# A change to a kernel

A Trainium2 kernel in Tile for eight cores. Each change is traced through the code before it is run; then its result is given, and at the end why.

## The inputs

From the reference program:

~~~python
D_MODEL = 1024
BATCH = 1
SEQ = 256
DEPTH = 2
GRID_W = 64
HEAD_DIM = 64
ATTN_HEADS = 8
ATTN_KV_HEADS = 2
ATTN_WIDTH = ATTN_HEADS * HEAD_DIM
KV_WIDTH = ATTN_KV_HEADS * HEAD_DIM
HY_HEADS = 4
HY_WIDTH = HY_HEADS * HEAD_DIM
HY_ORDER = 2
FN_GROUPS = 4
FN_WIDTH = FN_GROUPS * HEAD_DIM
D_MIX = ATTN_WIDTH + HY_WIDTH + FN_WIDTH
HY_PROJ = (HY_ORDER + 1) * HY_WIDTH
IN_COLS = ATTN_WIDTH + 2 * KV_WIDTH + HY_PROJ + FN_WIDTH
Q_BLOCK = 128
ROPE_THETA = 10000.0
SHORT_CONV = 3
HY_BANDS = 8
HY_POS_FEATS = 1 + 2 * HY_BANDS
HY_FILTER_WIDTH = 64
HY_FILTERS = HY_ORDER * 2 * HY_WIDTH
HY_FAST_DECAY_PCT = 0.3
HY_SLOW_DECAY_PCT = 1.5
HY_DECAY_TARGET = 1e-2
PEER_KEYS = 128
PEER_EXPERTS = PEER_KEYS * PEER_KEYS
PEER_HEADS = 8
PEER_DK = 256
PEER_TOPK = 16
PEER_TOKEN_BLOCK = 128
EPS = 1e-6
kernel_name = 'hybrid_attn_hyena_fnet_peer_encoder'
~~~

The reference program's inputs, by name, type and shape, before any split over the cores:

~~~text
x: bfloat16 [1, 256, 1024]
norm1_g: bfloat16 [2, 1024]
w_in: bfloat16 [2, 1024, 1792]
q_norm_g: bfloat16 [2, 64]
k_norm_g: bfloat16 [2, 64]
hy_conv_w: bfloat16 [2, 3, 768]
hy_conv_b: bfloat16 [2, 768]
hy_w1: bfloat16 [2, 17, 64]
hy_b1: bfloat16 [2, 64]
hy_freq1: bfloat16 [2, 64]
hy_w2: bfloat16 [2, 64, 64]
hy_b2: bfloat16 [2, 64]
hy_freq2: bfloat16 [2, 64]
hy_w3: bfloat16 [2, 64, 1024]
hy_bias: bfloat16 [2, 2, 256]
fn_w: bfloat16 [2, 4, 64, 64]
fn_b: bfloat16 [2, 256]
mix_norm_g: bfloat16 [2, 1024]
w_out: bfloat16 [2, 1024, 1024]
norm2_g: bfloat16 [2, 1024]
peer_w_query: bfloat16 [2, 1024, 2048]
peer_sub_keys: bfloat16 [2, 2, 8, 128, 128]
peer_u: bfloat16 [2, 16384, 1024]
peer_v: bfloat16 [2, 16384, 1024]
final_g: bfloat16 [1024]
~~~

## The kernel

This version passes the check below. Parts that the changes do not touch are left out, as marked.

~~~python
import math
import numpy as np
import ml_dtypes
import concourse.bass as bass
from concourse import mybir
from concourse.kernels.custom_comms.mesh import tile_mesh_allgather_device, tile_mesh_alltoall_device
BF = mybir.dt.bfloat16
F32 = mybir.dt.float32
U16 = mybir.dt.uint16
OP = mybir.AluOpType
AF = mybir.ActivationFunctionType
AX = mybir.AxisListType
G8 = [list(range(8))]
EPS = 1e-6
ALL = ("core_a", "core_b", "hbm")
def input_shard_spec():
    return {
        "peer_u": (None, ALL, None),
        "peer_v": (None, ALL, None),
        "w_out": (None, None, ALL),
        "peer_w_query": (None, None, ALL),
        "peer_sub_keys": (None, None, ALL, None, None),
        "fn_w": (None, ("core_a", "core_b"), None, "hbm"),
        "fn_b": (None, ALL),
        "hy_bias": (None, None, ALL),
    }
def consts():
# ... lines 28 to 44 left out
    e2 = np.zeros((128, 128)); e2[0, 127] = 1
    iota = np.tile(np.arange(128)[None], (128, 1))
    gi = np.zeros((128, 4)); gi[:64, 0] = 1 / 512; gi[:64, 1] = 1 / 512; gi[64:96, 2] = 1 / 256; gi[96:, 3] = 1 / 256
    on = np.ones((128, 128))
# ... lines 49 to 52 left out
    col = np.tile(np.arange(64), 4).astype(np.float64)
# ... lines 54 to 67 left out
def kernel(tc, ins, outs):
    nc = tc.nc
    C = {k: nc.inline_tensor(v, name="cst_" + k) for k, v in consts().items()}
    pid = nc.sync.partition_id()
    pools = []
    def pool(name, bufs=1, **kw):
        p = tc.tile_pool(name=name, bufs=bufs, **kw)
        pools.append(p)
        return p.__enter__()
# ... lines 77 to 83 left out
    def acc(shape, dt=F32):
        cnt[0] += 1
        return ps.tile(shape, dt, tag="acc", bufs=4, name=f"acc{cnt[0]}")
    def trp(shape, dt=BF, tag="tr"):
        cnt[0] += 1
        return ps.tile(shape, dt, tag=tag, bufs=2, name=f"{tag}{cnt[0]}")
    def st(shape, dt, tag, bufs=1, p=None):
        cnt[0] += 1
        return (p or sp).tile(shape, dt, tag=tag, bufs=bufs, name=f"{tag}_{cnt[0]}")
    V, S, T, GP = nc.vector, nc.scalar, nc.tensor, nc.gpsimd
# ... lines 94 to 96 left out
    SLOW = dict(allow_slow_non_contiguous=True)
    W = [dict() for _ in range(2)]
    x_in = ins["x"][0]
    xt = st([128, 2, 1024], BF, "stg", 2)
# ... lines 101 to 104 left out
    mats = cp.tile([128, 900], BF, name="mats")
# ... lines 106 to 109 left out
    w1f = cp.tile([17, 2, 64], F32, name="w1f")
    w1 = cp.tile([17, 2, 64], BF, name="w1")
    dma2(out=w1[:], in_=ins["hy_w1"].rearrange("l k c -> k l c"))
    zt = cp.tile([17, 256], F32, name="zt")
    dma2(out=zt[:], in_=C["z"][:, :])
    bb = cp.tile([128, 4], BF, name="bb")
    for i, n in enumerate(("hy_b1", "hy_freq1", "hy_b2", "hy_freq2")):
        dma3(out=bb[:, i:i + 1], in_=ins[n].rearrange("l k -> (l k)").unsqueeze(1), **SLOW)
    w2 = cp.tile([128, 64], BF, name="w2")
    dma3(out=w2[:], in_=ins["hy_w2"].rearrange("l k c -> (l k) c"))
    w2f = cp.tile([128, 128], F32, name="w2f")
    GP.memset(w2f[:], 0.0)
    def wp_win(l):
        W[l]["win"] = wp.tile([128, 8, 352], BF, name=f"win{l}")
        return W[l]["win"]
    def load_win(l, q1, p1, q2, p2):
        w = W[l]
        wi = ins["w_in"][l].rearrange("(k p) c -> p k c", p=128)
        win = w.get("win") or wp_win(l)
        q1(out=win[:, :, 0:64], in_=wi[:, :, bass.ds(p1 * 64, 64)])
        q2(out=win[:, :, 64:128], in_=wi[:, :, bass.ds(512 + (p2 // 4) * 64, 64)])
        q1(out=win[:, :, 128:192], in_=wi[:, :, bass.ds(640 + (p1 // 4) * 64, 64)])
        for j in range(3):
            q, pp = ((q2, p2), (q1, p1), (q2, p2))[j]
            q(out=win[:, :, 192 + 32 * j:224 + 32 * j], in_=wi[:, :, bass.ds(768 + 256 * j + pp * 32, 32)])
        q1(out=win[:, :, 288:352], in_=wi[:, :, bass.ds(1536 + (p1 // 2) * 64, 64)])
    load_win(0, dma, pid, dma, pid)
    qkg = cp.tile([128, 2, 2, 64], BF, name="qkg")
    dma(out=qkg[:, :, 0], in_=ins["q_norm_g"][:, :].partition_broadcast(128))
    dma(out=qkg[:, :, 1], in_=ins["k_norm_g"][:, :].partition_broadcast(128))
    ropet = cp.tile([128, 256], F32, name="ropet")
    dma(out=ropet[:], in_=C["rope"][:, :])
    decay = cp.tile([128, 2, 32], F32, name="decay")
    dma(out=decay[:], in_=C["decay"][:, :, bass.ds(pid * 32, 32)])
    w3 = cp.tile([128, 4, 32], BF, name="w3")
    dma(out=w3[:], in_=ins["hy_w3"].rearrange("l k (o c) -> (l k) o c", o=4)[:, :, bass.ds(pid * 32, 32)])
    hb = cp.tile([128, 2, 64], BF, name="hb")
    dma(out=hb[:], in_=ins["hy_bias"].rearrange("l o c -> l (o c)").partition_broadcast(128))
    cw = cp.tile([128, 2, 3, 3, 32], BF, name="cw")
# ... lines 149 to 151 left out
    NU = 5
    OB = 2
    def load_u0(k):
        u = st([128, 2, 1024], BF, "u", NU, up)
        dma(out=u[:], in_=ins["peer_u"][0, 256 * k:256 * k + 256].rearrange("(i p) d -> p i d", p=128))
        W[0].setdefault("u", []).append(u)
    load_u0(0)
    dft = cp.tile([128, 3, 2, 2, 256], BF, name="dft")
    dma(out=dft[:].rearrange("p a b c f -> p (a b c f)"), in_=C["dft"][:, :])
    FW, IV, FL = dft[:, 0], dft[:, 1], dft[:, 2]
    load_u0(1)
    xo = cp.tile([128, 2, 128], BF, name="xo")
    dma(out=xo[:], in_=x_in[:, bass.ds(pid * 128, 128)].rearrange("(t p) d -> p t d", p=128))
    cb = cp.tile([1, 2, 3, 32], BF, name="cb")
    dma(out=cb[:], in_=ins["hy_conv_b"].rearrange("l (a c) -> l a c", a=3)[:, :, bass.ds(pid * 32, 32)].unsqueeze(0))
    dd = cp.tile([64, 128], BF, name="dd")
    dma3(out=dd[:], in_=C["dd"][:, :])
    fnw = cp.tile([64, 2, 32], BF, name="fnw")
    dma3(out=fnw[:], in_=ins["fn_w"].rearrange("l o k c -> k (l o) c"))
    colb = cp.tile([128, 4], BF, name="colb")
# ... lines 172 to 177 left out
    col = cp.tile([128, 4], F32, name="col")
    grow = cp.tile([128, 4, 128], BF, name="grow")
# ... lines 180 to 182 left out
    sel = cp.tile([128, 16], BF, name="sel")
    dma(out=sel[:], in_=C["mats"][:, bass.ds(pid * 16, 16)])
    def load_mid(l, after=None):
        w = W[l]
        wo = ins["w_out"][l]
        w["wout"] = wt = wp.tile([128, 8, 128], BF, name=f"wout{l}")
        if after is not None:
            hold(wt[0:1, 0, 0:1], after)
            hold(wt[64:65, 0, 0:1], after)
            hold(wt[96:97, 0, 0:1], after)
        dma(out=wt[0:64], in_=wo[0:512].rearrange("(s p) c -> p s c", p=64))
        dma(out=wt[64:96], in_=wo[512:768].rearrange("(s p) c -> p s c", p=32))
        dma(out=wt[96:128], in_=wo[768:1024].rearrange("(s p) c -> p s c", p=32))
        w["wq"] = wq = st([128, 8, 256], BF, "wq")
        dma(out=wq[:], in_=ins["peer_w_query"][l].rearrange("(k p) c -> p k c", p=128))
        w["keys"] = kt = wp.tile([128, 2, 128], BF, name=f"keys{l}")
        dma(out=kt[:], in_=ins["peer_sub_keys"][l, :, 0].rearrange("a k d -> k a d"))
    turn = [0]
    class Exchange:
        def __init__(self, *outs):
            turn[0] ^= 1
            self.cm = tc.collective(replica_groups=G8, shared_outs=list(outs), sems=len(outs), stream="ab"[turn[0]])
            self.cc = self.cm.__enter__()
            self.sems = list(self.cc.sems)
            self.left = len(outs)
        def send(self, out, src, wait=True, **kw):
            sem = self.sems.pop(0)
            self.cc.remote_dma_broadcast_einops(out, src, remote_sem=sem, **kw)
            w = lambda: self.cc.wait_inc(sem, 16, acquire=[out])
            return w() if wait else w
        def gather(self, out, src, pat="R p f -> S p R f", wait=True):
            return self.send(out, src, wait, repeat=pat)
        def swap(self, out, src):
            self.send(out, src, rearrange="R P S F -> S P R F")
        def close(self):
            self.cm.__exit__(None, None, None)
    def hold(dst, src, eng=None):
        (eng or GP).tensor_copy(dst, src)
    def load_u(l, ks, after=None, eng=None):
        W[l].setdefault("u", [])
        for k in ks:
            u = st([128, 2, 1024], BF, "u", NU, up)
            if after is not None:
                hold(u[0:1, 0, 0:1], after, eng)
            dma(out=u[:], in_=ins["peer_u"][l, 256 * k:256 * k + 256].rearrange("(i p) d -> p i d", p=128))
            W[l]["u"].append(u)
    def load_v(l, ks, after=None):
        W[l].setdefault("v", [])
        for k in ks:
            v = st([128, 4, 1024], BF, "v", 4, vp)
            if after is not None:
                hold(v[0:1, 0, 0:1], after)
            dma(out=v[:], in_=ins["peer_v"][l, 512 * k:512 * k + 512].rearrange("(i p) d -> p i d", p=128))
            W[l]["v"].append(v)
    nhalf = cp.tile([128, 16], F32, name="nhalf")
    GP.memset(nhalf[:], -0.5)
    def rsq(dst, src, n):
        GP.tensor_tensor(dst, src, nhalf[:, 0:n], OP.pow)
    def prep_small():
        tcs = cp.tile([128, 2, 2, 4, 64], F32, name="tcs")
# ... lines 243 to 253 left out
    def prep_cd():
        a = trp([64, 2, 2, 32], F32, "uu")
        for l in range(2):
            for i in range(2):
                T.matmul(a[:, l, i], dd[:, 64 * i:64 * i + 64], fnw[:, l], start=True, stop=True)
        cdw = cp.tile([64, 2, 64], BF, name="cdw")
        V.tensor_copy(cdw[:], a[:].rearrange("p l a c -> p l (a c)"))
        return cdw
    spec = {}
    def prep_filter():
# ... lines 264 to 269 left out
        GP.tensor_scalar(bbf[:, 3:4], bbf[:, 3:4], 0.5 / math.pi, None, OP.mult)
        def sine(out, pre, b, f):
            u = st([128, 256], F32, "hs", 2)
            V.tensor_scalar(u[:], pre, bbf[:, b:b + 1], bbf[:, f:f + 1], OP.add, OP.mult)
            k = st([128, 256], F32, "hs", 2)
            V.tensor_scalar(k[:], u[:], 12582912.0, 12582912.0, OP.add, OP.subtract)
            V.tensor_tensor(u[:], u[:], k[:], OP.subtract)
            S.activation(out, u[:], AF.Sin, scale=6.283185)
# ... lines 278 to 298 left out
        S.activation(sq[:], h3[:].rearrange("p t l a b c -> p t (l a b c)"), AF.Square)
        GP.memset(h3[0:1, 0, :, :, 1], 0.0)
        pd = st([128, 2, 2, 4, 32], BF, "qs", 2)
        yield
        for t in range(2):
            h = h3[:, t].rearrange("p l a b c -> p (l a) b c")
            GP.tensor_tensor(pd[:, t, 0], h[:, :, 0], h[:, :, 1], OP.add)
            GP.tensor_tensor(pd[:, t, 1], h[:, :, 0], h[:, :, 1], OP.subtract)
        sqd = st([128, 2, 4, 32], BF, "sqd")
        s5 = sq[:].rearrange("p t (a b c) -> p t a b c", b=2, c=32)
        for t in range(2):
            V.tensor_tensor(sqd[:, t], s5[:, t, :, 0], s5[:, t, :, 1], OP.add)
        a = trp([128, 1], F32, "uu")
        for t in range(2):
            T.matmul(a[:], sqd[:, t].rearrange("p a c -> p (a c)"), ones[:, 0:1], start=t == 0, stop=t == 1)
        n2 = st([128, 1], F32, "n2")
        V.tensor_scalar(n2[:], a[:], EPS, None, OP.add)
        r1 = st([128, 1], F32, "r1")
        rsq(r1[:], n2[:], 1)
        a = trp([128, 2, 2, 128], F32, "uu")
        for fc in range(2):
# ... lines 320 to 324 left out
        kk = cp.tile([128, 2, 2, 2, 2, 32], F32, name="kk")
        nk = cp.tile([128, 2, 2, 2, 2, 32], F32, name="nk")
        eye32 = st([128, 128], F32, "eye32")
        GP.tensor_copy(eye32[:], ident)
        rnb = st([128, 128], F32, "rnb")
        V.tensor_copy(rnb[:], r1[:].to_broadcast([128, 128]))
        b = trp([128, 128], F32, "uu")
        T.matmul(b[:], rnb[:], eye32[:], start=True, stop=True)
        rn = st([128, 128], F32, "rn")
        S.copy(rn[:], b[:])
        a4 = a[:].rearrange("p f s (l c) -> p (f s) l c", l=2)
        for l in range(2):
# ... lines 337 to 339 left out
            nf = nk[:, :, :, l].rearrange("p f s o c -> p f s (o c)")
            V.tensor_tensor(kf[:, :, 0], kf[:, :, 0], hb[:, l].unsqueeze(1).to_broadcast([128, 2, 64]), OP.add)
            S.copy(nf[:, :, 0], kf[:, :, 1])
            V.tensor_scalar(nf[:, :, 1], kf[:, :, 1], -1.0, None, OP.mult)
            spec.update(kk=kk, nk=nk)
# ... lines 345 to 348 left out
    def step():
        next(bg[0], None)
    def prep_k(l):
        kT = st([128, 2, 128], BF, "kT")
        tr = trp([128, 2, 128])
        for p in range(2):
            T.transpose(tr[:, p], W[l]["keys"][:, p], ident)
        S.copy(kT[:], tr[:])
        W[l]["kT"] = kT
    def prep_u(l):
        w = W[l]
        w["ut"] = []
        n = 0
        for c in range(8):
            ut = st([128, 8, 2, 128], BF, f"ut{c}", 1, up)
            w["ut"].append(ut)
            u = w["u"][c]
            for k4 in range(2):
                deep = fst["deep"]
                tr = trp([128, 4, 2, 128], BF) if deep == "tr" else acc([128, 4, 2, 128], BF) if deep and n % 2 else trp([128, 4, 2, 128], BF, "uu")
                for kk in range(4):
                    k = 4 * k4 + kk
                    for i in range(2):
                        T.transpose(tr[:, kk, i], u[:, i, 128 * k:128 * k + 128], ident)
                (V.tensor_copy if n % 2 and not act_only[0] else S.copy)(ut[:, 4 * k4:4 * k4 + 4], tr[:])
                n += 1
                yield n
    filler = [iter(())]
    act_only = [False]
    fst = dict(n=0, deep=False)
    def fill(n, deep=False):
        for _ in range(n):
            fst["deep"] = deep
            if next(filler[0], None) is not None:
                fst["n"] += 1
    def need(n):
        fill(max(0, n - fst["n"]))
    def warm(n, tag="uu"):
        a = trp([128, 512], F32, tag)
        for _ in range(n):
            T.matmul(a[:], ident, dft[:, 0].rearrange("p a b f -> p (a b f)")[:, 0:512], start=True, stop=True)
    def xtile():
        t32 = st([128, 8, 65], F32, "xT", 2)
        return t32, t32[:].bitcast(BF)
    def first_x():
        junk = st([128, 1024], BF, "oj", OB)
        ss, xT = [], []
        xg = st([128, 2, 1024], BF, "mg")
        for t in range(2):
            V.tensor_tensor(xg[:, t], xt[:, t], g1r[:], OP.mult)
            tr = trp([128, 8, 128])
            for k in range(8):
                T.transpose(tr[:, k], xg[:, t, 128 * k:128 * k + 128], ident)
            if t == 0:
                step()
            _, x = xtile()
            S.copy(x[:, :, 0:128], tr[:])
            if t:
                step()
            xT.append(x)
        for t in range(2):
            b = st([128, 1], F32, "ss", 2)
            S.activation(junk[:], xt[:, t], AF.Square, accum_out=b[:])
            ss.append(b)
        return xT, [xo[:, 0], xo[:, 1]], ss
    def rms_of(ss, eng=None):
        s = st([128, 1], F32, "ms", 2)
        (eng or V).tensor_scalar(s[:], ss, 1.0 / 1024, EPS, OP.mult, OP.add)
        r = st([128, 1], F32, "r", 2)
        rsq(r[:], s[:], 1)
        return s, r
    def got_rms(x):
        ss = st([128, 1], F32, "ss", 2)
        V.reduce_sum(ss[:], x[:, :, 128:130].bitcast(F32).rearrange("p r s -> p s r"), axis=AX.X)
        return ss
    class Send:
        def __init__(self, g, rows=False):
            self.g, self.rows = g, rows
            self.o32, self.yg = {}, {}
        def put(self, t, y):
            o = self.o32[t] = st([128, 65], F32, "ob", 2)
            b = o[:].bitcast(BF)[:, 0:128]
            if not self.rows:
                self.yg[t] = st([128, 128], BF, "yg", 2)
                b = self.yg[t][:]
            V.tensor_tensor(b, y, self.g, OP.mult)
            junk = st([128, 128], BF, "sqj")
            S.activation(junk[:], y, AF.Square, accum_out=o[:, 64:65])
        def go(self, t, ex, x):
            if not self.rows:
                tr = trp([128, 128])
                T.transpose(tr[:], self.yg[t][:], ident)
                V.tensor_copy(self.o32[t][:].bitcast(BF)[:, 0:128], tr[:])
            ex.gather(x[0][:], self.o32[t][:])
            return x[1]
    def mixer(l, xT, own, ss):
        w = W[l]
        win = w["win"]
        pa, r, e2 = [], [], []
        for t in range(2):
            s, q = rms_of((ss[t] if l == 0 else got_rms(xT[t]))[:], GP if l == 0 else V)
            r.append(q)
            e = st([128, 1], F32, "e2", 2)
            GP.tensor_scalar(e[:], s[:], EPS, None, OP.mult)
            e2.append(e)
            a = acc([128, 288])
            for k in range(8):
                T.matmul(a[:], xT[t][:, k, 0:128], win[:, k, 0:288], start=k == 0, stop=k == 7)
            pa.append(a)
            if l and t == 0:
                fill(2)
        pf = acc([64, 256])
        def proj_f():
            for t in range(2):
                for k in range(8):
                    T.matmul(pf[:, 128 * t:128 * t + 128], win[:, k, 288:352], xT[t][:, k, 0:128], start=k == 0, stop=k == 7)
        if l:
            proj_f()
        vv = st([128, 2, 64], BF, "vv")
        uw, rq, norms = [], [], []
        for t in range(2):
            q2 = pa[t][:, 0:128].rearrange("p (q d) -> p q d", q=2)
            sq = st([128, 2, 64], F32, "qksq", 2)
            m1 = st([128, 2, 64], F32, "m1", 2)
            m2 = st([128, 2, 64], F32, "m2", 2)
            S.activation(sq[:], q2, AF.Square)
            S.activation(vv[:, t], pa[t][:, 128:192], AF.Copy, scale=r[t][:])
            V.tensor_tensor(m1[:], q2, tcs[:, t, 0, 2 * l:2 * l + 2], OP.mult)
            s4 = st([128, 2], F32, "s4", 2)
            V.reduce_sum(s4[:], sq[:], axis=AX.X)
            V.scalar_tensor_tensor(s4[:], s4[:], 1.0 / 64, e2[t][:].to_broadcast([128, 2]), OP.mult, OP.add)
            r4 = st([128, 2], F32, "r4", 2)
            rsq(r4[:], s4[:], 2)
            qh = pa[t][:, 0:128].rearrange("p (qa h i) -> p qa h i", h=2, i=16)
            ts = tcs[:, t, 1, 2 * l:2 * l + 2].rearrange("p q (a h i) -> p (q a) h i", a=2, h=2)
            mh = m2[:].rearrange("p q (a h i) -> p (q a) h i", a=2, h=2)
            for h in range(2):
                V.tensor_tensor(mh[:, :, h], qh[:, :, 1 - h], ts[:, :, h], OP.mult)
            V.tensor_tensor(m1[:], m1[:], m2[:], OP.add)
            if l == 0:
                if t:
                    act_only[0] = True
                    fill(2, "tr")
                    act_only[0] = False
                step()
                if t == 0:
                    proj_f()
                    cd.append(prep_cd())
            def norm(t=t, m1=m1, r4=r4):
                b = st([128, 2, 64], BF, "rq", 2)
                V.tensor_tensor(b[:], m1[:], r4[:].unsqueeze(2).to_broadcast([128, 2, 64]), OP.mult)
                rq.append(b)
            norms.append(norm)
        for t in range(2):
            norms[t]()
        for t in range(2):
            u = st([128, 3, 96], BF, "uw", 2)
            V.scalar_tensor_tensor(u[:], pa[t][:, 192:288].unsqueeze(1).to_broadcast([128, 3, 96]), r[t][:],
                                   cw[:, l].rearrange("p j a c -> p j (a c)"), OP.mult, OP.mult)
            uw.append(u)
        pfs = st([64, 256], BF, "pfs")
        S.copy(pfs[:], pf[:])
        mix = st([128, 256], BF, "mix")
        sqm = st([128, 256], BF, "sqm")
        if l:
            act_only[0] = True
            fill(1)
            act_only[0] = False
        tr = trp([64, 2, 256])
# ... lines 518 to 520 left out
        qkT = st([64, 2, 256], BF, "qkT")
        S.copy(qkT[:], tr[:])
        if l == 0:
            step()
        y = acc([128, 2, 96])
        for t in range(2):
            ops = [(sh0, uw[t][:, 0]), (ident, uw[t][:, 1]), (sh2, uw[t][:, 2]),
                   (ed0, uw[0][:, 0]) if t else (ed2, uw[1][:, 2]),
                   (ones[0:1, :], cb[:, l].rearrange("o a c -> o (a c)"))]
            for i, (a, b) in enumerate(ops):
                T.matmul(y[:, t], a, b, start=i == 0, stop=i == 4)
        sc = acc([128, 2, 256])
        for t in range(2):
            T.matmul(sc[:, t], qkT[:, 0, 128 * t:128 * t + 128], qkT[:, 1], start=True, stop=True)
        hv = st([128, 2, 96], BF, "hv")
        S.copy(hv[:], y[:])
        def hy_spec(zin, o):
            uf = acc([128, 2, 2, 32])
            for cs in range(2):
                for fc in range(2):
                    for t in range(2):
                        T.matmul(uf[:, cs, fc], FW[:, t, cs, 128 * fc:128 * fc + 128], zin[:, t], start=t == 0, stop=t == 1)
            p1 = st([128, 2, 2, 32], BF, "p1")
            p2 = st([128, 2, 2, 32], BF, "p2")
            V.tensor_tensor(p1[:], uf[:], kk[:, :, 0, l, o].unsqueeze(1).to_broadcast([128, 2, 2, 32]), OP.mult)
            V.tensor_tensor(p2[:], uf[:], nk[:, :, :, l, o].rearrange("p f s c -> p s f c"), OP.mult)
            return p1, p2
        fv = trp([128, 2, 64], F32)
        for t in range(2):
            T.matmul(fv[:, t], pfs[:, 128 * t:128 * t + 128], cd[0][:, l], start=True, stop=True)
        fvs = st([128, 2, 64], BF, "fvs")
        for t in range(2):
            S.activation(fvs[:, t], fv[:, t], AF.Copy, scale=r[t][:])
        mx = st([128, 2], F32, "mx")
        pe = [st([128, 256], BF, f"pe{t}") for t in range(2)]
        z = st([128, 2], F32, "z")
        V.reduce_max(mx[:], sc[:], axis=AX.X)
        V.tensor_scalar(mx[:], mx[:], -0.125, None, OP.mult)
        for t in range(2):
            S.activation(pe[t][:], sc[:, t], AF.Exp, bias=mx[:, t:t + 1], scale=0.125, accum_out=z[:, t:t + 1])
        kk, nk = spec["kk"], spec["nk"]
        p1, p2 = hy_spec(hv[:, :, 0:32], 0)
# ... lines 563 to 566 left out
        x2g = st([96, 256], BF, "x2g")
        S.copy(x2T[64:96], tr[:])
        fo = trp([128, 256], F32, "uu")
        n = 0
        for t in range(2):
            for cs in range(2):
                T.matmul(fo[96:128], fvs[:, t, 32 * cs:32 * cs + 32], FL[:, t, cs], start=n == 0, stop=n == 3, tile_position=(0, 96))
                n += 1
        yo = acc([128, 2, 32])
        for t in range(2):
            n = 0
            for fc in range(2):
                for cs in range(2):
                    for src in (p1[:, cs, fc], p2[:, 1 - cs, fc]):
                        T.matmul(yo[:, t], IV[:, fc, cs, 128 * t:128 * t + 128], src, start=n == 0, stop=n == 7)
                        n += 1
        z1 = st([128, 2, 32], BF, "z1")
# ... lines 584 to 591 left out
        for t in range(2):
# ... lines 593 to 595 left out
            b = st([128, 2, 128], BF, "pT", 2)
            S.copy(b[:], tr[:])
            pT.append(b)
        yo = acc([128, 256])
        n = 0
        for fc in range(2):
            for cs in range(2):
                for src in (p1[:, cs, fc], p2[:, 1 - cs, fc]):
                    T.matmul(yo[64:96], src, IV[:, fc, cs], start=n == 0, stop=n == 7, tile_position=(0, 64))
                    n += 1
        ao = acc([64, 2, 128])
        for t in range(2):
            for k in range(2):
# ... lines 609 to 611 left out
            step()
        V.tensor_scalar(x2g[64:96], x2T[64:96], col[64:96, l:l + 1], None, OP.mult)
        V.tensor_scalar(mix[96:128], fo[96:128], col[96:128, 2 + l:3 + l], col[96:128, l:l + 1], OP.add, OP.mult)
        S.activation(sqm[96:128], fo[96:128], AF.Square, bias=col[96:128, 2 + l:3 + l])
        S.activation(mix[0:64], ao[:].rearrange("p t c -> p (t c)"), AF.Copy, scale=col[0:64, l:l + 1])
        S.activation(sqm[0:64], ao[:].rearrange("p t c -> p (t c)"), AF.Square)
        V.tensor_tensor(mix[64:96], yo[64:96], x2g[64:96], OP.mult)
        mu = st([96, 256], F32, "hs", 2)
        V.tensor_tensor(mu[64:96], yo[64:96], x2T[64:96], OP.mult)
        S.activation(sqm[64:96], mu[64:96], AF.Square)
        warm(2)
        a = acc([128, 2, 4])
        for t in range(2):
            T.matmul(a[:, t], sqm[:, 128 * t:128 * t + 128], gind, start=True, stop=True)
        gs = st([128, 8], F32, "gs")
        V.tensor_copy(gs[:], a[:].rearrange("p t g -> p (t g)"))
        mg = st([128, 8, 256], BF, "mg")
        gsr = st([128, 8, 8], F32, "gsr")
        x1 = [xtile() for _ in range(2)]
        ex = Exchange(mg[:], gsr[:], x1[0][0][:], x1[1][0][:])
        w0 = ex.gather(mg[:], mix[:], wait=False)
        w1 = ex.gather(gsr[:], gs[:], wait=False)
        w0()
        w1()
        if l == 0:
            V.tensor_copy(iox[:], iota.unsqueeze(2).to_broadcast([128, 128, 8]))
        prep_k(l)
        act_only[0] = True
        fill(3, True)
        loads(l, 0, mg[0:1, 0, 0:1])
        s8 = st([128, 8], F32, "s8")
        V.reduce_sum(s8[:], gsr[:].rearrange("p r s -> p s r"), axis=AX.X)
        rb, Rt, ms, y1 = [], [], [], []
        for t in range(2):
            b = st([128, 4], F32, "r8", 2)
            V.tensor_scalar(b[:], s8[:, 4 * t:4 * t + 4], EPS, None, OP.add)
            rsq(b[:], b[:], 4)
            rb.append(b)
        out = Send(grow[:, l])
        def rows_r(t):
            b = st([128, 4, 32], BF, "rb", 2)
            V.tensor_copy(b[:], rb[t][:].unsqueeze(2).to_broadcast([128, 4, 32]))
            a = trp([128, 128], F32)
            T.matmul(a[:], b[:].rearrange("p g c -> p (g c)"), ident, start=True, stop=True)
            b = st([128, 128], BF, "Rt", 2)
            S.copy(b[:], a[:])
            Rt.append(b)
        def scale(t):
            m = st([128, 8, 128], BF, "oj", OB)
            V.tensor_tensor(m[:], mg[:, :, 128 * t:128 * t + 128], Rt[t][:].unsqueeze(1).to_broadcast([128, 8, 128]), OP.mult)
            ms.append(m)
        def w_out(t):
            a = acc([128, 128])
            for k in range(8):
                T.matmul(a[:], ms[t][:, k], w["wout"][:, k], start=k == 0, stop=k == 7)
            y1.append(a)
        def resid(t):
            b = st([128, 128], F32, "own", 4)
            V.tensor_tensor(b[:], y1[t][:], own[t], OP.add)
            y1[t] = b
        x1T = []
        rows_r(0)
        fill(1)
        scale(0)
        rows_r(1)
        scale(1)
        w_out(0)
        resid(0)
        out.put(0, y1[0][:])
        w_out(1)
        resid(1)
        x1T.append(out.go(0, ex, x1[0]))
        out.put(1, y1[1][:])
        x1T.append(out.go(1, ex, x1[1]))
        act_only[0] = False
        ex.close()
        y1 = [b[:] for b in y1]
        fill(3, True)
        loads(l, 1, x1T[1][0:1, 0, 0:1])
        return x1T, y1
    def peer(l, xT, own):
        w = W[l]
        sc, hT, r, aq, qs, Rs = [], [], [], [], [], []
        s2 = st([128, 2, 2, 128], F32, "sco")
        v16 = st([128, 2, 2, 16], F32, "v16")
        i16 = st([128, 2, 2, 16], U16, "i16")
        bv = st([128, 2, 16], F32, "bv")
        bp = st([128, 2, 16], U16, "bp")
        def query(t):
            _, q = rms_of(got_rms(xT[t])[:])
            r.append(q)
            a = acc([128, 2, 128])
            for p in range(2):
                for k in range(8):
                    T.matmul(a[:, p], w["wq"][:, k, 128 * p:128 * p + 128], xT[t][:, k, 0:128], start=k == 0, stop=k == 7)
            b = st([128, 2, 2, 128], BF, "qs", 2)
            S.copy(b[:, 0], a[:])
            qs.append(b)
            aq.append(a)
        def row(t):
            rbb = st([128, 128], BF, "rbb", 2)
            GP.tensor_copy(rbb[:], r[t][:].to_broadcast([128, 128]))
            a = trp([128, 128], F32)
            T.matmul(a[:], rbb[:], ident, start=True, stop=True)
            b = st([128, 128], BF, "R", 2)
            S.copy(b[:], a[:])
            Rs.append(b)
        def low(t):
            V.tensor_tensor(qs[t][:, 1], aq[t][:], qs[t][:, 0], OP.subtract)
        def scores(t):
            a = acc([128, 2, 128])
            for p in range(2):
                for h in range(2):
                    T.matmul(a[:, p], qs[t][:, h, p], w["kT"][:, p], start=h == 0, stop=h == 1)
            sc.append(a)
        def scaled(t, eng):
            b = st([128, 8, 128], BF, "hTt", 2)
            eng.tensor_tensor(b[:], xT[t][:, :, 0:128], Rs[t][:].unsqueeze(1).to_broadcast([128, 8, 128]), OP.mult)
            hT.append(b)
        act_only[0] = True
        query(0)
        query(1)
# ... lines 734 to 741 left out
        scaled(0, V)
        scaled(1, GP)
        gas = [[st([128, 4, 128], BF, f"ga{t}{i4}") for i4 in range(4)] for t in range(2)]
        half = {}
        def pre(t, i4, part=None):
            need(4 * i4 + 4)
            a = half[0] if part == 1 else acc([128, 4, 128])
            half[0] = a
            for ii in (range(4) if part is None else range(2 * part, 2 * part + 2)):
                for k in range(8):
                    T.matmul(a[:, ii], w["ut"][2 * i4 + ii // 2][:, k, ii % 2], hT[t][:, k], start=k == 0, stop=k == 7)
            if part != 0:
                S.activation(gas[t][i4][:], a[:], AF.Gelu)
        if l == 0:
            act_only[0] = False
        fill(2)
        act_only[0] = True
        pre(0, 0)
        fill(1)
        for t, i4 in ((0, 1), (1, 0)):
            for part in range(2):
                pre(t, i4, part)
                fill(1)
        tp = [(t, p) for t in range(2) for p in range(2)]
        for t in range(2):
# ... lines 767 to 776 left out
        for a0, na, nb, o in ((0, 2, 16, 0), (2, 6, 8, 32), (8, 8, 1, 80)):
            V.tensor_tensor(cd[:, :, o:o + na * nb].rearrange("p t (a b) -> p t a b", a=na),
                            v16[:, :, 0, a0:a0 + na].unsqueeze(3).to_broadcast([128, 2, na, nb]),
                            v16[:, :, 1, 0:nb].unsqueeze(2).to_broadcast([128, 2, na, nb]), OP.add)
        for t, p in tp[0:1]:
            V.max_index(i16[:, t, p, 8:16], v16[:, t, p, 8:16], s2[:, t, p])
# ... lines 783 to 796 left out
        gz = st([128, 2], F32, "gz")
        q2, sh, a1, b1, o2 = [st([128, 2, 16], U16, n) for n in ("q2", "sh", "a1", "b1", "o2")]
        abf = st([128, 2, 2, 16], BF, "abf")
        V.tensor_tensor(ge[:], bv[:], bv[:, :, 0:1].to_broadcast([128, 2, 16]), OP.subtract)
        for t in range(2):
            V.max_index(bp[:, t, 8:16], bv[:, t, 8:16], cd[:, t])
        for t in range(2):
            V.tensor_tensor(ge[:, t], ge[:, t], r[t][:].to_broadcast([128, 16]), OP.mult)
        S.activation(ge[:], ge[:], AF.Tanh, scale=0.5)
        gd = st([128, 2, 16], F32, "gd")
        GP.tensor_scalar(gd[:], ge[:], -1.0, 1.0, OP.mult, OP.add)
        for part in range(2):
            pre(1, 1, part)
            fill(2)
        pre(0, 2)
        pre(0, 3)
        V.tensor_scalar(q2[:], bp[:], 80, 3, OP.is_lt, OP.mult)
        V.tensor_scalar(o2[:], bp[:], 80, 35, OP.is_ge, OP.mult)
        V.scalar_tensor_tensor(sh[:], bp[:], 32.0, q2[:], OP.is_lt, OP.add)
        V.scalar_tensor_tensor(o2[:], bp[:], 32.0, o2[:], OP.is_ge, OP.add)
        V.tensor_tensor(a1[:], bp[:], sh[:], OP.logical_shift_right)
        for t, p in tp[3:4]:
            V.max_index(i16[:, t, p, 8:16], v16[:, t, p, 8:16], s2[:, t, p])
        V.tensor_tensor(b1[:], a1[:], sh[:], OP.logical_shift_left)
        V.scalar_tensor_tensor(abf[:, :, 0], o2[:], -2.0, a1[:], OP.mult, OP.add)
        V.tensor_tensor(abf[:, :, 1], bp[:], b1[:], OP.subtract)
        i16f = st([128, 4, 16], BF, "i16f")
        V.tensor_copy(i16f[:], i16[:].rearrange("p t a k -> p (t a) k"))
        eq = st([128, 64, 16], BF, "eq")
        V.tensor_tensor(eq[:], iota[:, 0:16].unsqueeze(1).to_broadcast([128, 64, 16]),
                        abf[:].rearrange("p t a k -> p (t a k)").unsqueeze(2).to_broadcast([128, 64, 16]), OP.is_equal)
        eq4 = eq[:].rearrange("p (g k) a -> p g k a", g=4)
        V.tensor_tensor(eq4, eq4, i16f[:].unsqueeze(2).to_broadcast([128, 4, 16, 16]), OP.mult)
        V.reciprocal(gd[:], gd[:])
        V.scalar_tensor_tensor(ge[:], ge[:], 1.0, gd[:], OP.add, OP.mult)
        for n in (8, 4, 2):
            V.tensor_tensor(eq[:, :, 0:n], eq[:, :, 0:n], eq[:, :, n:2 * n], OP.add)
        e2v = eq[:].rearrange("p (t g) a -> p t g a", t=2)
        V.tensor_tensor(pk[:, :, 0:2].rearrange("p t a k -> p t (a k)"), e2v[:, :, :, 0], e2v[:, :, :, 1], OP.add)
        V.reduce_sum(gz[:], ge[:], axis=AX.X)
        V.reciprocal(gz[:], gz[:])
        V.tensor_tensor(pk[:, :, 2], ge[:], gz[:].unsqueeze(2).to_broadcast([128, 2, 16]), OP.mult)
        rk = st([128, 6, 8, 16], BF, "rk")
        gts = [st([128, 8, 16, 16], BF, "gt", 2) for _ in range(2)]
        ex = Exchange(rk[:], *[g[:].rearrange("p s i t -> p s (i t)") for g in gts])
        ex.gather(rk[:], pk[:].rearrange("p t q k -> p (t q) k"), "R p q k -> S p q R k")
        loads(l, 2, rk[0:1, 0, 0, 0:1])
        a = acc([128, 3, 32])
        for q in range(3):
            for t in range(2):
                T.matmul(a[:, q, 16 * t:16 * t + 16], rk[:, 3 * t + q].rearrange("p r k -> p (r k)"), sel[:], start=True, stop=True)
        ijg = st([128, 3, 32], BF, "ijg")
        V.tensor_copy(ijg[:], a[:])
        act_only[0] = False
        pre(1, 2)
        stgs = [st([128, 128, 16], BF, "stg", 2) for _ in range(2)]
        oi, oj = {}, {}
        bc = lambda q, c: ijg[:, q, 8 * c:8 * c + 8].unsqueeze(1).to_broadcast([128, 128, 8])
        def hot_i(c, eng):
            oi[c] = st([128, 128, 8], BF, "oi", OB)
            V.tensor_tensor(oi[c][:], iox[:], bc(0, c), OP.is_equal)
            eng.tensor_tensor(oi[c][:], oi[c][:], bc(2, c), OP.mult)
        def hot_j(c):
            oj[c] = st([128, 128, 8], BF, "oj", OB)
            V.tensor_tensor(oj[c][:], iox[:], bc(1, c), OP.is_equal)
        def gates(c):
            for b in range(2):
                a = trp([128, 4, 128], F32, ("tr", "uu")[b])
                for q in range(4):
                    T.matmul(a[:, q], oj[c][:, :, 4 * b + q], oi[c][:, :, 4 * b + q], start=True, stop=True)
                o = 8 * (c % 2) + 4 * b
                (V.tensor_copy if b and c < 2 else S.copy)(stgs[c // 2][:, :, o:o + 4].rearrange("p e t -> p t e"), a[:])
        def swap(h):
            ex.swap(gts[h][:].rearrange("p s i t -> p s (i t)"), stgs[h][:].rearrange("p (s i) t -> p s (i t)", s=8))
        def weigh(h, i4):
            v = gas[h][i4][:].rearrange("p i (s t) -> p i s t", s=8)
            V.tensor_tensor(v, v, gts[h][:, :, 4 * i4:4 * i4 + 4].rearrange("p s i t -> p i s t"), OP.mult)
        hot_i(1, GP)
        hot_i(0, V)
        hot_j(0)
        hot_j(1)
        pre(1, 3, 0)
        gates(0)
        gates(1)
        swap(0)
        hot_i(3, GP)
        hot_i(2, V)
        hot_j(2)
        pre(1, 3, 1)
        S.activation(dume[:], gas[1][3][0:1, 3, 0:1], AF.Exp)
        gates(2)
        weigh(0, 0)
        weigh(0, 1)
        hot_j(3)
        vb = [acc([128, 512]) for _ in range(4)]
        def vmm(h, d, i):
            T.matmul(vb[2 * h + d][:], gas[h][i // 4][:, i % 4], w["v"][i // 4][:, i % 4, 512 * d:512 * d + 512],
                     start=i == 0, stop=i == 15)
        for i in range(4):
            for d in range(2):
                vmm(0, d, i)
        gates(3)
        swap(1)
# ... lines 900 to 903 left out
        for i in range(4, 16):
            for d in range(2):
                vmm(0, d, i)
        for i4 in range(4):
            weigh(1, i4)
        osts = [st([128, 8, 128], BF, "oj", OB) for _ in range(2)]
        for d in range(2):
            (V.tensor_copy if d else S.copy)(osts[0][:, 4 * d:4 * d + 4], vb[d][:].rearrange("p (s d) -> p s d", s=4))
        orc = [st([128, 8, 128], BF, "oi", OB) for _ in range(2)]
        xs = [xtile() for _ in range(2)]
        ex = Exchange(orc[0][:], orc[1][:], xs[0][0][:], xs[1][0][:])
        ex.swap(orc[0][:], osts[0][:])
        loads(l, 5, orc[0][0:1, 0, 0:1])
        y2 = []
        out = Send(grow[:, 2]) if l == 0 else Send(grow[:, 3], True)
        def finish(t):
            a = acc([128, 128])
            for k in range(8):
                T.matmul(a[:], ident, orc[t][:, k], start=k == 0, stop=k == 7)
            b = st([128, 128], F32, "own", 4)
            V.tensor_tensor(b[:], a[:], own[t], OP.add)
            y2.append(b[:])
            out.put(t, b[:])
            xs[t] = out.go(t, ex, xs[t])
        for i in range(12):
            for d in range(2):
                vmm(1, d, i)
            if i == 9:
                finish(0)
        for d in range(2):
            for i in range(12, 16):
                vmm(1, d, i)
            src = vb[2 + d][:].rearrange("p (s d) -> p s d", s=4)
            S.copy(osts[1][:, 4 * d:4 * d + 2], src[:, 0:2])
            V.tensor_copy(osts[1][:, 4 * d + 2:4 * d + 4], src[:, 2:4])
        ex.swap(orc[1][:], osts[1][:])
        if l == 0:
            filler[0] = prep_u(1)
            fst["n"] = 0
            fill(3, True)
        else:
            warm(1)
        finish(1)
        ex.close()
        return y2, xs
    def loads(l, at, g):
        if l == 0:
            if at == 0:
                load_u(0, range(5, 7), g)
            elif at == 1:
                load_u(0, range(7, 8), g)
                load_v(0, range(3), g)
                hold(wp_win(1)[0:1, 0, 0:1], g)
                load_win(1, dma, pid, dma, pid)
            elif at == 2:
                load_v(0, range(3, 4), g)
                load_mid(1, g)
            elif at == 4:
                load_u(1, range(3), g)
            elif at == 5:
                load_u(1, range(3, 5), g, V)
        else:
            if at == 0:
                load_v(1, range(1, 2), g)
            elif at == 1:
                load_v(1, range(2, 4), g)
    order = tc.manual_schedule(engines={T.engine, V.engine, S.engine, nc.sync.engine})
    order.__enter__()
    dume = st([1, 1], F32, "dume")
    V.memset(dume[:], 0.0)
    S.activation(dume[:], dume[:], AF.Sin)
    bg[0] = prep_filter()
    xT, own, ss = first_x()
    a = trp([128, 512], F32, "uu")
    for _ in range(3):
        T.matmul(a[:], ident, mats[:, 0:512], start=True, stop=True)
    step()
    step()
    S.activation(dume[:], dume[:], AF.Exp)
    tcs = prep_small()
    load_mid(0)
    for k in range(2, 5):
        load_u0(k)
    filler[0] = prep_u(0)
    iox = cp.tile([128, 128, 8], BF, name="iox")
    x1T, own = mixer(0, xT, own, ss)
    own, xT = peer(0, x1T, own)
    load_u(1, range(5, 8), xT[1][0:1, 0, 0:1])
    load_v(1, range(1), xT[1][0:1, 0, 0:1])
    x1T, own = mixer(1, xT, own, None)
    _, fin = peer(1, x1T, own)
    for t in range(2):
        _, q = rms_of(got_rms(fin[t])[:])
        ot = st([128, 8, 128], BF, "hTt", 2)
        V.tensor_scalar(ot[:], fin[t][:, :, 0:128], q[:], None, OP.mult)
        (dma2 if t else dma)(out=outs[0][0, 128 * t:128 * t + 128], in_=ot[:].rearrange("p r d -> p (r d)"))
    order.__exit__(None, None, None)
    for p in reversed(pools):
        p.__exit__(None, None, None)
~~~

## The check

Each version is built for the chip and then run in the instruction-level simulator with its race detector on. The run must end, and the outputs must be finite and agree with the reference within bounds. A version can fail by a data race, a semaphore race, a deadlock, NaN or inf, wrong values, a read of memory that it has not written, or a refusal by the build. The simulator fills memory that was never written with NaN and refuses most reads of bytes that still belong to an earlier tile. Tile gives a tile its slot at its first write; tiles of one tag take their slots in the order in which the code first writes them, while other ready work may be reordered; a deadlock over slots is found when the kernel is built.

## Change 1, to the kernel above

~~~diff
--- before.py
+++ after.py
@@ -408,15 +408,13 @@
             xT.append(x)
         for t in range(2):
             b = st([128, 1], F32, "ss", 2)
-            S.activation(junk[:], xt[:, t], AF.Square, accum_out=b[:])
+            S.activation(junk[:], xt[:, t], AF.Square, scale=1.0 / 32, accum_out=b[:])
             ss.append(b)
         return xT, [xo[:, 0], xo[:, 1]], ss
-    def rms_of(ss, eng=None):
-        s = st([128, 1], F32, "ms", 2)
-        (eng or V).tensor_scalar(s[:], ss, 1.0 / 1024, EPS, OP.mult, OP.add)
+    def rms_of(ss):
         r = st([128, 1], F32, "r", 2)
-        rsq(r[:], s[:], 1)
-        return s, r
+        GP.tensor_scalar(r[:], ss, EPS, -0.5, OP.add, OP.pow)
+        return r
     def got_rms(x):
         ss = st([128, 1], F32, "ss", 2)
         V.reduce_sum(ss[:], x[:, :, 128:130].bitcast(F32).rearrange("p r s -> p s r"), axis=AX.X)
@@ -433,7 +431,7 @@
                 b = self.yg[t][:]
             V.tensor_tensor(b, y, self.g, OP.mult)
             junk = st([128, 128], BF, "sqj")
-            S.activation(junk[:], y, AF.Square, accum_out=o[:, 64:65])
+            S.activation(junk[:], y, AF.Square, scale=1.0 / 32, accum_out=o[:, 64:65])
         def go(self, t, ex, x):
             if not self.rows:
                 tr = trp([128, 128])
@@ -441,22 +439,20 @@
                 V.tensor_copy(self.o32[t][:].bitcast(BF)[:, 0:128], tr[:])
             ex.gather(x[0][:], self.o32[t][:])
             return x[1]
-    def mixer(l, xT, own, ss):
+    def project(l, t, x, ss):
+        if ss is None:
+            ss = got_rms(x)
+        q = rms_of(ss[:])
+        e = st([128, 1], F32, "e2", 2)
+        GP.tensor_scalar(e[:], ss[:], EPS, EPS, OP.add, OP.mult)
+        a = acc([128, 288])
+        for k in range(8):
+            T.matmul(a[:], x[:, k, 0:128], W[l]["win"][:, k, 0:288], start=k == 0, stop=k == 7)
+        return a, q, e
+    def mixer(l, xT, own, ss, first=None):
         w = W[l]
         win = w["win"]
-        pa, r, e2 = [], [], []
-        for t in range(2):
-            s, q = rms_of((ss[t] if l == 0 else got_rms(xT[t]))[:], GP if l == 0 else V)
-            r.append(q)
-            e = st([128, 1], F32, "e2", 2)
-            GP.tensor_scalar(e[:], s[:], EPS, None, OP.mult)
-            e2.append(e)
-            a = acc([128, 288])
-            for k in range(8):
-                T.matmul(a[:], xT[t][:, k, 0:128], win[:, k, 0:288], start=k == 0, stop=k == 7)
-            pa.append(a)
-            if l and t == 0:
-                fill(2)
+        pa, r, e2 = zip(*((first[t] if first and t in first else project(l, t, xT[t], ss and ss[t])) for t in range(2)))
         pf = acc([64, 256])
         def proj_f():
             for t in range(2):
@@ -644,8 +640,7 @@
         rb, Rt, ms, y1 = [], [], [], []
         for t in range(2):
             b = st([128, 4], F32, "r8", 2)
-            V.tensor_scalar(b[:], s8[:, 4 * t:4 * t + 4], EPS, None, OP.add)
-            rsq(b[:], b[:], 4)
+            GP.tensor_scalar(b[:], s8[:, 4 * t:4 * t + 4], EPS, -0.5, OP.add, OP.pow)
             rb.append(b)
         out = Send(grow[:, l])
         def rows_r(t):
@@ -689,7 +684,7 @@
         fill(3, True)
         loads(l, 1, x1T[1][0:1, 0, 0:1])
         return x1T, y1
-    def peer(l, xT, own):
+    def peer(l, xT, own, then=None):
         w = W[l]
         sc, hT, r, aq, qs, Rs = [], [], [], [], [], []
         s2 = st([128, 2, 2, 128], F32, "sco")
@@ -698,7 +693,7 @@
         bv = st([128, 2, 16], F32, "bv")
         bp = st([128, 2, 16], U16, "bp")
         def query(t):
-            _, q = rms_of(got_rms(xT[t])[:])
+            q = rms_of(got_rms(xT[t])[:])
             r.append(q)
             a = acc([128, 2, 128])
             for p in range(2):
@@ -809,7 +804,7 @@
             pre(1, 1, part)
             fill(2)
         pre(0, 2)
-        pre(0, 3)
+        pre(0, 3, 0)
         V.tensor_scalar(q2[:], bp[:], 80, 3, OP.is_lt, OP.mult)
         V.tensor_scalar(o2[:], bp[:], 80, 35, OP.is_ge, OP.mult)
         V.scalar_tensor_tensor(sh[:], bp[:], 32.0, q2[:], OP.is_lt, OP.add)
@@ -848,6 +843,7 @@
         ijg = st([128, 3, 32], BF, "ijg")
         V.tensor_copy(ijg[:], a[:])
         act_only[0] = False
+        pre(0, 3, 1)
         pre(1, 2)
         stgs = [st([128, 128, 16], BF, "stg", 2) for _ in range(2)]
         oi, oj = {}, {}
@@ -925,22 +921,21 @@
             y2.append(b[:])
             out.put(t, b[:])
             xs[t] = out.go(t, ex, xs[t])
-        for i in range(12):
-            for d in range(2):
-                vmm(1, d, i)
-            if i == 9:
-                finish(0)
-        for d in range(2):
-            for i in range(12, 16):
-                vmm(1, d, i)
-            src = vb[2 + d][:].rearrange("p (s d) -> p s d", s=4)
-            S.copy(osts[1][:, 4 * d:4 * d + 2], src[:, 0:2])
-            V.tensor_copy(osts[1][:, 4 * d + 2:4 * d + 4], src[:, 2:4])
+        parts = [(0, 512), (512, 256), (768, 256)]
+        for n, (c, wd) in enumerate(parts):
+            a = vb[2 + n] if n < 2 else acc([128, 512])
+            for i in range(16):
+                T.matmul(a[:, 0:wd], gas[1][i // 4][:, i % 4], w["v"][i // 4][:, i % 4, c:c + wd], start=i == 0, stop=i == 15)
+                if n == 1 and i == 3:
+                    finish(0)
+            (S.copy if n == 2 else V.tensor_copy)(osts[1][:, c // 128:(c + wd) // 128], a[:, 0:wd].rearrange("p (s d) -> p s d", d=128))
         ex.swap(orc[1][:], osts[1][:])
         if l == 0:
             filler[0] = prep_u(1)
             fst["n"] = 0
-            fill(3, True)
+            fill(1, True)
+            then(xs[0])
+            fill(2, True)
         else:
             warm(1)
         finish(1)
@@ -959,9 +954,9 @@
                 load_v(0, range(3, 4), g)
                 load_mid(1, g)
             elif at == 4:
-                load_u(1, range(3), g)
+                load_u(1, range(2), g)
             elif at == 5:
-                load_u(1, range(3, 5), g, V)
+                load_u(1, range(2, 3), g, V)
         else:
             if at == 0:
                 load_v(1, range(1, 2), g)
@@ -987,13 +982,14 @@
     filler[0] = prep_u(0)
     iox = cp.tile([128, 128, 8], BF, name="iox")
     x1T, own = mixer(0, xT, own, ss)
-    own, xT = peer(0, x1T, own)
-    load_u(1, range(5, 8), xT[1][0:1, 0, 0:1])
+    first = {}
+    own, xT = peer(0, x1T, own, lambda x: first.update({0: project(1, 0, x, None)}))
+    load_u(1, range(3, 8), xT[1][0:1, 0, 0:1])
     load_v(1, range(1), xT[1][0:1, 0, 0:1])
-    x1T, own = mixer(1, xT, own, None)
+    x1T, own = mixer(1, xT, own, None, first)
     _, fin = peer(1, x1T, own)
     for t in range(2):
-        _, q = rms_of(got_rms(fin[t])[:])
+        q = rms_of(got_rms(fin[t])[:])
         ot = st([128, 8, 128], BF, "hTt", 2)
         V.tensor_scalar(ot[:], fin[t][:, :, 0:128], q[:], None, OP.mult)
         (dma2 if t else dma)(out=outs[0][0, 128 * t:128 * t + 128], in_=ot[:].rearrange("p r d -> p (r d)"))
~~~

### Trace

1. The hunks, in order.
   - `first_x`: `scale=1.0 / 32` on the Square into `b` (tag `ss`).
   - `rms_of`: one GP `tensor_scalar` with `OP.add, OP.pow` into tag `r`. Tag `ms` and the engine argument go.
   - `Send.put`: the same scale into `o[:, 64:65]`.
   - New `project(l, t, x, ss)`: tags `ss`, `r`, `e2`, `acc`. It replaces the mixer's first loop, and the `fill(2)` there goes.
   - `r8`: one GP `tensor_scalar` replaces V plus `rsq`.
   - `peer`: new argument `then`, and `query` takes the single return of `rms_of`.
   - `pre(0, 3)` is split, its second part moved behind the `ijg` copy.
   - The second-half v matmuls become column parts 512, 256, 256 in `vb[2]`, `vb[3]` and a new `acc`. `finish(0)` moves.
   - `fill(3, True)` becomes `fill(1, True)`, `then(xs[0])`, `fill(2, True)`.
   - `loads`: at 4, u tiles 0-1. At 5, tile 2. Tiles 3-7 load after `peer(0)`.
   - Main code: `first` passes the early projection to `mixer(1)`.

2. Arithmetic of the norms. By the Trainium skill's ScalarE page, ACTIVATE computes func(scale * in + bias), so Square with scale 1/32 gives x²/1024. The accumulator holds the mean over 1024 columns in `first_x`, and each core's share of it in `put`. `got_rms` adds eight shares. Both producers are scaled, and every reader (`project`, `query`, the output loop) goes through the new `rms_of`, which adds EPS and raises to -0.5. Old `e2` was (sum/1024 + EPS)·EPS. New `e` is `(ss + EPS) * EPS` from the scaled `ss`. Equal, with no consumer left on the old scale.

3. Operands of the GP instructions. `ss`, `s8`, `r` and `r8` are fp32 SBUF tiles, so the rule that GpSimd cannot access PSUM is not touched. `pow` already runs on GP in `rsq`, and two-scalar `GP.tensor_scalar` with immediates already stands in `gd`. The Trainium skill does not say whether `pow` is excluded as the second scalar op. `r8` takes `[128, 4]` in and out, shapes equal.

4. `zip(*(...))` over `(a, q, e)` yields `pa, r, e2` in that order. For l = 0, `first` is None and `ss and ss[t]` is the tile. For l = 1, `first` holds key 0, so t = 1 runs `project(1, 1, xT[1], None)` and takes `got_rms`. Later printed lines only index these tuples.

5. Does `project(1, 0, ...)` read bytes that exist? `finish(0)` sets `xs[t] = out.go(...)`, which returns `x[1]`, the BF view. It runs at n = 1, i = 3, before `then(xs[0])`. The gather waits with `acquire=[out]` on the fp32 view of the same tile. `W[1]["win"]` is set by `hold(wp_win(1)[0:1, 0, 0:1], g)` and `load_win(1, ...)` at 1. Reading an exchanged tile before `ex.close()` also occurs for `mg` and `orc[0]`, each behind its own wait. The acquire wait closes this.

6. The column parts. n = 0: `c, wd = 0, 512`, `osts[1][:, 0:4]`. n = 1: 512, 256, slice 4:6. n = 2: 768, 256, slice 6:8. Source columns in v are 0-511, 512-767, 768-1023, which cover 1024 once. Each part runs i = 0..15 with start at 0 and stop at 15. `finish(0)` interrupts n = 1 after i = 3, but its matmuls go to another `acc` tile and its transpose to tag `tr`. The Trainium skill's PSUM page limits a clearing start to the 2 KiB bank and quadrants it writes, and two live tiles do not share a bank. The open group in `vb[3]` keeps its bits.

7. Slots of `acc`, four. `vb[0]` and `vb[1]` are released by the copies into `osts[0]`, earlier on V and S. Then `vb[2]`, `vb[3]`, the `finish(0)` tile and the n = 2 tile need at most four. The V copy of n = 0 precedes `finish(0)`'s V work and depends only on finished matmuls. T's transpose in `go` waits for `yg`, which waits for that copy, not for later T work. After n = 2 come `pa[0]`, the deep filler tile at n = 1, `finish(1)`, then `pa[1]` and `pf`. The filler and finish tiles are evacuated by instructions that do not wait on `pa[0]`. At most three stay live when `y` and `sc` are due, and `uw` and `pfs` then free those.

8. `pre(0, 3, 0)` stores its tile in `half[0]`. Until `pre(0, 3, 1)` the printed code calls no other `pre`, only an `acc` for `sel`. Part 1 picks up the same tile, writes ii = 2..3 and runs Gelu into `gas[0][3]`. The start flags clear bits, not the data of finished ii = 0..1. `weigh(0, 3)` must follow; the place lies in lines 900-903, left out, but `vmm(0, ...)` with i up to 15 stands behind them. All Gelu writes precede that place.

9. The u list. `prep_u(1)` indexes `w["u"][c]` when the generator runs. `fill(1)` and `fill(2)` reach counts 1, 2, 3: both halves of u0, the first of u1. The list holds 0-2 by the at-4 load (its call is in left-out lines) and the at-5 load. Tiles 3-7 are appended before `mixer(1)` fills further. `ut0` and `ut1` have one slot each, and their layer-0 readers (`pre(1, 0, ...)` and before) are earlier on T. The index cannot run past the list.

10. Slots of u, five: does the removed `fill(2)` make a cycle? At `load_u(1, range(3, 8))` tiles 3 and 4 take free slots, u5 takes that of u0. u6 needs count 4, u7 needs count 6. Old counts before the mixer's gather were 3 + 2 + 1 = 6; now 3 + 1 = 4. So the hold and DMA of u7 wait until `fill(3, True)` behind the gather in the code. Count 4 comes from `fill(1)` on T, before the `qkT` transposes, and needs only u1 and a `uu` slot.

11. The cycle would need T's transposes at counts 5 and 6 to depend on something behind u7's hold or DMA. T before them needs `rq`, `uw` and so on, hence GP's `rsq` results. GP is not in `manual_schedule`, so those ready GP instructions may be placed ahead of a hold that has no slot. The sync queue is in code order, but the next printed sync load is `load_v(1, range(1), ...)`, which T needs only in `peer(1)`. The evacuations of counts 5-7 are on S (`act_only` True), which at that point reads nothing gathered by the mixer. The engine that carries the `wait_inc` is not printed. Even if the gather stood behind u7 on sync, a cycle would require that wait on T or S. The printed lines close no cycle.

12. Small tags. `r` and `e2` have two slots. The peer's two `r` tiles are last read by the `ge` multiply, before `then`, so the early `r` gets a slot; `mixer(1)` takes the other. `ss` is read by two GP instructions and released. `osts` and `orc` are unchanged in tag and count. SBUF does not grow, since `ms` disappears.

13. Forecast weighing. The riskiest accesses are the early read of `xs[0]`, closed by the gather's `acquire=[out]`, and u7's later slot, closed by T's independence from the loads behind it. Remaining doubt: `pow` in the GP `tensor_scalar` and the unseen engine of the collective's waits. No printed line produces a fault, so the version is expected to pass.

Verdict before the run: it passes the check (chance of passing: 76 in 100).

### Result

The version was refused by the build.

~~~text
AssertionError: tensor_scalar on nc.gpsimd: op0=add and op1=pow must each be one of bypass, add, subtract, mult, max, min, is_equal, is_gt, is_ge, is_le, is_lt, the Pool engine's TENSOR_SCALAR op set (neuron-cc: NCC_IXCG966 "Instruction engine check failed (Pool)"; a bit-vector op pair is a Vector-engine-only form there, NCC_IBIR766). not_equal and the bit-vector ops run on nc.vector.tensor_scalar; divide, pow, mod and abs_max on neither engine's tensor_scalar
~~~

## Trying a fix

The message refuses a `tensor_scalar` on `nc.gpsimd` with `op0=add` and `op1=pow`; `pow` is outside the Pool engine's listed set. Two new lines have that pair: `GP.tensor_scalar(r[:], ss, EPS, -0.5, OP.add, OP.pow)` in `rms_of`, and the `r8` line in `mixer`, which takes `s8`. `rms_of` is reached first, through `project` in `mixer(0)`. The old code kept `pow` inside `rsq`, a `GP.tensor_tensor` against `nhalf`; the two-scalar precedent in `gd` uses only `mult` and `add`. A repair can add EPS with a legal scalar op and raise to -0.5 through `rsq`, at both places. Moving the pair to Vector would not serve, since the message excludes `pow` there too. The `e` line uses `add` and `mult`, both listed.

~~~diff
--- before.py
+++ after.py
@@ -414,5 +414,6 @@
     def rms_of(ss):
         r = st([128, 1], F32, "r", 2)
-        GP.tensor_scalar(r[:], ss, EPS, -0.5, OP.add, OP.pow)
+        GP.tensor_scalar(r[:], ss, EPS, None, OP.add)
+        rsq(r[:], r[:], 1)
         return r
     def got_rms(x):
@@ -641,5 +642,6 @@
         for t in range(2):
             b = st([128, 4], F32, "r8", 2)
-            GP.tensor_scalar(b[:], s8[:, 4 * t:4 * t + 4], EPS, -0.5, OP.add, OP.pow)
+            GP.tensor_scalar(b[:], s8[:, 4 * t:4 * t + 4], EPS, None, OP.add)
+            rsq(b[:], b[:], 4)
             rb.append(b)
         out = Send(grow[:, l])
~~~

Both places now use `add` alone and then the `tensor_tensor` form of `pow` that the passing kernel used. The in-place `rsq` repeats the old `r8` code, and no tile or tag is added, so SBUF does not grow. The refusal came early in the build, so it may have hidden a slot deadlock around the early `project` or the five `u` slots. Counts 5 and 6 on T need no gathered data, which speaks against one. Chance of passing: 79 in 100.

The patched version passed the check.

The pass confirms the cure at both `OP.add, OP.pow` places; nothing was run on a chip. Neither hunk was tested alone. It adds no order beyond the power's need for the sum, and gives up only the single-instruction form. "Counts 5 and 6 on T need no gathered data" is false: they transpose the u tile held on `orc[0]`, behind `project(1, 1, ...)`, which reads gathered `xT[1]`. They need nothing from the gather into `mg`.

## Why change 1 failed

The rule comes from the message: each op of a Pool `tensor_scalar` must be in a listed set, and an op's place as first or second makes no difference. Before the change every printed power went through `rsq`, a `tensor_tensor` that the build accepts on GpSimd, and at both places EPS was added by a separate `tensor_scalar` whose ops are in the set. That separation protected both places.

On a chip. The build refuses this version, so no program exists and nothing reaches a chip.

The trace in hindsight. Step 3 went wrong. It had the right op in hand and asked whether `pow` is excluded as the second scalar op, then left the question open. What it leaned on was `rsq`, where `pow` is an op of `tensor_tensor`, and `gd`, where the two-scalar GP form carries `OP.mult, OP.add`. Neither shows `pow` inside a `tensor_scalar`. The printed code gave a hint: `rsq` reads a constant tile, `nhalf` filled with -0.5, to supply one exponent, and the old `rms_of` and `r8` spent a separate `tensor_scalar` on EPS before it.

Step 13 listed `pow` as remaining doubt but ranked the early read of `xs[0]` and the slot of u7 above it. Its closing claim that no printed line produces a fault is false. Steps 11 and 13 also speak of an engine that carries the collective's wait; here `wait_inc` declares the count, itself holds no engine, and makes this core's later uses of the buffers in `acquire` wait. The refusal left the ordering and slot claims of steps 5 to 12 unrun. The patched version keeps those lines and passes, so no fault showed there, though a pass does not prove each reason given.

To carry over. When a change fuses two elementwise operations into one `tensor_scalar`, check each op against the set that this instruction allows on that engine; an op accepted in `tensor_tensor` on the same engine settles nothing.
